# A change to a kernel

A Trainium2 kernel in raw Bass. Each change is traced through the code before it is run; then its result is given, and at the end why.

## The inputs

From the reference program:

~~~python
D_MODEL = 1024
BATCH = 1
SEQ = 1024
DEPTH = 1
GRID_W = 64
CTX_LEN = 256
MIX_WIDTH = D_MODEL
ATTN_WIDTH = D_MODEL // 2
HEAD_DIM = 64
N_Q_HEADS = ATTN_WIDTH // HEAD_DIM
N_KV_HEADS = 2
GQA_GROUP = N_Q_HEADS // N_KV_HEADS
WINDOW = 128
BLOCK = 128
CONV_WIDTH_CH = MIX_WIDTH - ATTN_WIDTH
CONV_KERNEL = 31
FFN_HIDDEN = 2816
FFN_CONV = 3
ROPE_BASE = 10000.0
ROPE_AXIS_DIM = HEAD_DIM // 2
NORM_EPS = 1e-6
NEG_INF = -1e30
Q_COLS = N_Q_HEADS * HEAD_DIM
KV_COLS = N_KV_HEADS * HEAD_DIM
GLU_COLS = 2 * CONV_WIDTH_CH
IN_COLS = Q_COLS + 2 * KV_COLS + GLU_COLS
kernel_name = "hybrid_window_gqa_conformer_convffn_dit_layer"
_drawn_inputs = setup_inputs
def setup_inputs(seed: int = 0) -> dict:
    key = jax.random.key(seed)
    ks = jax.random.split(key, 24)
    f32 = jnp.float32
    def nrm(k, shape, scale):
        return jax.random.normal(k, shape, f32) * scale
    L = DEPTH
    return {
        "x": nrm(ks[0], (BATCH, SEQ, D_MODEL), 1.0),
        "c": nrm(ks[1], (BATCH, D_MODEL), 1.0),
        "ctx": nrm(ks[2], (BATCH, CTX_LEN, D_MODEL), 1.0),
        "c_ctx": nrm(ks[3], (D_MODEL,), 1.0),
        "w_mod": nrm(ks[4], (L, D_MODEL, 6 * D_MODEL), 0.5 * D_MODEL ** -0.5),
        "b_mod": nrm(ks[5], (L, 6 * D_MODEL), 0.02),
        "norm_mix_w": 1.0 + nrm(ks[6], (L, D_MODEL), 0.02),
        "w_in": nrm(ks[7], (L, D_MODEL, IN_COLS), D_MODEL ** -0.5),
        "q_norm_w": 1.0 + nrm(ks[8], (L, HEAD_DIM), 0.02),
        "k_norm_w": 1.0 + nrm(ks[9], (L, HEAD_DIM), 0.02),
        "sink_logit": nrm(ks[10], (L, N_Q_HEADS), 0.5),
        "conv_w": nrm(ks[11], (L, CONV_KERNEL, CONV_WIDTH_CH), CONV_KERNEL ** -0.5),
        "conv_b": nrm(ks[12], (L, CONV_WIDTH_CH), 0.02),
        "conv_norm_w": 1.0 + nrm(ks[13], (L, CONV_WIDTH_CH), 0.02),
        "conv_norm_b": nrm(ks[14], (L, CONV_WIDTH_CH), 0.02),
        "w_out": nrm(ks[15], (L, MIX_WIDTH, D_MODEL), MIX_WIDTH ** -0.5),
        "norm_ffn_w": 1.0 + nrm(ks[16], (L, D_MODEL), 0.02),
        "w_up": nrm(ks[17], (L, D_MODEL, 2 * FFN_HIDDEN), D_MODEL ** -0.5),
        "ffn_conv_w": nrm(ks[18], (L, FFN_CONV, 2 * FFN_HIDDEN), FFN_CONV ** -0.5),
        "ffn_conv_b": nrm(ks[19], (L, 2 * FFN_HIDDEN), 0.02),
        "w_down": nrm(ks[20], (L, FFN_HIDDEN, D_MODEL), FFN_HIDDEN ** -0.5),
    }
def setup_inputs(seed=0):
    import zlib
    import numpy as np
    out = dict(_drawn_inputs(seed))
    spreads = {}
    factors = {'ctx': 4.848,
     'b_mod': 2.882,
     'norm_mix_w': 8.0,
     'q_norm_w': 8.0,
     'k_norm_w': 8.0,
     'sink_logit': 8.0,
     'conv_b': 21.568,
     'conv_norm_w': 31.651,
     'conv_norm_b': 31.278,
     'norm_ffn_w': 8.0,
     'ffn_conv_b': 8.0}
    for name, (base, spread) in spreads.items():
        noise = np.random.default_rng([zlib.crc32(name.encode()), seed]).standard_normal(out[name].shape)
        drawn = base * np.exp(spread * noise) if base else spread * noise
        out[name] = jnp.asarray(drawn.astype(out[name].dtype))
    for name, factor in factors.items():
        out[name] = (out[name] * factor).astype(out[name].dtype)
    return out
~~~

## The kernel

This version passes the check below. Parts that the changes do not touch are left out, as marked.

~~~python
import math
from contextlib import ExitStack
import concourse.bass as bass
from concourse import mybir
F32 = mybir.dt.float32
F32R = mybir.dt.float32r
ALU = mybir.AluOpType
ACT = mybir.ActivationFunctionType
AX = mybir.AxisListType
P = 128
D = 1024
T = 1024
CTX = 256
KT = D // P
# ... lines 15 to 18 left out
NH = 8
NG = 2
GQ = NH // NG
# ... lines 22 to 24 left out
CC = 512
CTL = CC // P
TAPS = 31
# ... lines 28 to 34 left out
C_C, C_CTX, C_NMIX, C_NFFN, C_BMOD = 0, 8, 16, 24, 32
# ... lines 36 to 40 left out
N_COLS = C_CONVW + CTL * TAPS
# ... lines 42 to 44 left out
    def at(self, kib, name, shape, dt=F32):
        return self.nc.alloc_sbuf_tensor_at(name, shape, dt, offset=self.base + int(kib * 1024))
def build(nc, x, c, ctx, c_ctx, w_mod, b_mod, norm_mix_w, w_in, q_norm_w, k_norm_w, sink_logit,
# ... lines 48 to 50 left out
    with es:
        mem = Memory(nc, 16512)
        at = mem.at
        ps = es.enter_context(nc.psum_tensor("ps", [P, 8, HALF], F32))
# ... lines 55 to 57 left out
        wo_in = [sem(f"wo_in{i}") for i in range(4)]
# ... lines 59 to 62 left out
        ones = at(1, "ones", [P, P])
        mask_prev = at(1.5, "mask_prev", [P, P], F32R)
        mask_next = at(2, "mask_next", [P, P], F32R)
        cols = at(2.5, "cols", [P, N_COLS])
        scal = at(4.25, "scal", [P, 256])
        g1b = at(5.5, "g1b", [P, D])
        g2b = at(9.5, "g2b", [P, D])
# ... lines 70 to 74 left out
        nat = scal[:, 0:16].rearrange("p (k two) -> p k two", two=2)
# ... lines 76 to 80 left out
        mod2 = scal[:, 84:100]
# ... lines 82 to 87 left out
        def f(ap):
            return ap.bitcast(F32)
# ... lines 90 to 98 left out
        with ExitStack() as s1:
# ... lines 100 to 150 left out
            def _(pe):
# ... lines 152 to 154 left out
                for v, n in enumerate((N_A, 4 * FT, 4 * FT, TAPS * CTL)):
# ... lines 156 to 167 left out
                def mod_item(k):
# ... lines 169 to 171 left out
                    for j in range(16):
                        last = pe.matmul(ps[:, 7, 2 * j:2 * j + 2], wm[:, k % NV, j * P:(j + 1) * P], nat[:, k, :],
                                         start=(k == 0 and j == 0), stop=(k == KT - 1), skip_group_check=True)
# ... lines 175 to 194 left out
            def _(act):
# ... lines 196 to 200 left out
                act.activation(nat[:, :, 0], cols[:, C_C:C_C + KT], ACT.Silu).then_inc(silu_done, 1)
                act.activation(nat[:, :, 1], cols[:, C_CTX:C_CTX + KT], ACT.Silu).then_inc(silu_done, 1)
# ... lines 203 to 210 left out
                for n in range(2 * KT):
                    hh, k = divmod(n, KT)
                    act.wait_ge(xT, n + 1)
                    act.activation(xnT[:, k, hh * HALF:(hh + 1) * HALF], ps[:, n % 7, :], ACT.Copy).then_inc(xT_out, 1)
# ... lines 215 to 222 left out
                for k in range(KT):
                    act.wait_ge(h_mod, k + 1)
                    act.activation(hx[:, k, 0, :], xnT[:, k, :], ACT.Copy).then_inc(h_hi, 1)
                act.wait_ge(hc_mod, KT)
                act.activation(hcx[:, :, 0, :], hc32[:], ACT.Copy).then_inc(hc_hi, 1)
            @block.vector
            def _(dve):
                dve.wait_ge(vecT, 1)
                dve.tensor_copy(cols[:], ps[:, 7, 0:N_COLS]).then_inc(cols_done, 1)
                dve.wait_ge(sq_done, TT + CT)
                dve.tensor_scalar(ss, ss, 1.0 / D, EPS, ALU.mult, ALU.add).then_inc(ms_done, 1)
# ... lines 234 to 236 left out
                for t in range(TT + CT):
                    v = xs[:, t, :] if t < TT else cx[:, t - TT, :]
                    dve.tensor_scalar(v, v, rst[:, t:t + 1], None, ALU.mult).then_inc(xn_done, 1)
                for i, c0 in enumerate((C_FW0, C_FW1, C_FW2, C_FB)):
                    for g in range(2):
                        dve.tensor_copy(ffs[:, :, 4 * g + i], cols[:, c0 + g * FT:c0 + (g + 1) * FT]).then_inc(ffs_done, 1)
                dve.wait_ge(row_in, 48)
                dve.tensor_scalar(sinks[:, 1, :], sinks[:, 0, :], -1.0, None, ALU.mult).then_inc(ffs_done, 1)
                dve.wait_ge(mod_mm, KT)
                m = ps[:, 7, 0:32].rearrange("p (j two) -> p j two", two=2)
                for i, dst in enumerate((modl, modc)):
                    dve.tensor_tensor(out=dst, in0=m[:, :, i], in1=cols[:, C_BMOD:C_BMOD + 16], op=ALU.add).then_inc(mod_done, 1)
                dve.wait_ge(mod_done, 2)
                for src, dst in ((modl, A1), (modc, Ac)):
                    dve.scalar_tensor_tensor(out=dst, in0=src[:, 8:16], scalar=1.0, in1=cols[:, C_NMIX:C_NMIX + KT],
                                             op0=ALU.add, op1=ALU.mult).then_inc(ab_done, 1)
                dve.wait_ge(ab_done, 2)
                dve.wait_ge(xT_out, 2 * KT)
                def low(k):
                    dve.wait_ge(h_hi, k + 1)
                    dve.tensor_tensor(out=hx[:, k, 1, :], in0=xnT[:, k, :], in1=f(hx[:, k, 0, :]), op=ALU.subtract).then_inc(h_lo, 1)
                for k in range(KT):
                    dve.tensor_scalar(xnT[:, k, :], xnT[:, k, :], A1[:, k:k + 1], modl[:, k:k + 1], ALU.mult, ALU.add).then_inc(h_mod, 1)
# ... lines 260 to 263 left out
                dve.tensor_tensor(out=hcx[:, :, 1, :], in0=hc32[:], in1=f(hcx[:, :, 0, :]), op=ALU.subtract).then_inc(h_lo, 1)
        UW = T + 2 * PAD
        u = at(18, "u", [P, CTL, UW])
        cacc = at(34.75, "cacc", [P, CTL, T])
# ... lines 268 to 276 left out
        POOL_CT = CTL - 2
        DVE_CT = [ct for ct in range(CTL) if ct != POOL_CT]
        NGL = 2 * CTL
        with ExitStack() as s2:
# ... lines 281 to 291 left out
            def _(sp):
                for n in range(NGL):
                    if n:
                        sp.wait_ge(gw_lo, n)
                    sp.dma_start(gw_raw[:], win[:, :, glu_col(n):glu_col(n) + P]).then_inc(gw_in, 16)
                    if n >= 2:
                        sp.wait_ge(qw_lo, n - 1)
                    sp.dma_start(qw_raw[:, n % 2, :], w_in[0, n * P:(n + 1) * P, 0:QKV]).then_inc(qw_in[n % 2], 16)
            @block.tensor
            def _(pe):
# ... lines 302 to 316 left out
                for m in range(CT + TT):
                    b = 2 * (m % 4)
                    pe.wait_ge(u_done, 3 if m < 2 else CTL)
# ... lines 320 to 335 left out
            def _(act):
                def split_glu(n):
# ... lines 338 to 340 left out
                    act.activation(gwh[:, n % 2], gw_raw[:], ACT.Copy).then_inc(gw_hi, 1)
                def split_qkv(k):
                    act.wait_ge(qw_in[k % 2], 16 * (k // 2 + 1))
                    act.activation(qwh[:, k, :], qw_raw[:, k % 2, :], ACT.Copy).then_inc(qw_hi, 1)
# ... lines 345 to 349 left out
                for n in range(NGL):
                    act.wait_ge(gl_mm, n + 1)
                    if n % 2 == 0:
                        ct, b = n // 2, 2 * (n % 4)
                        act.activation(u[:, ct, PAD:PAD + T], ps[:, b:b + 2, :].rearrange("p b n -> p (b n)"),
# ... lines 355 to 358 left out
                for m in range(CT + TT):
                    b = 2 * (m % 4)
                    act.wait_ge(qkv_mm, m + 1)
                    if m >= CT:
                        act.activation(qraw[:, m - CT, :], ps[:, b, :], ACT.Copy)
                    act.activation(kvraw[:, m, :], ps[:, b + 1, 0:KVC], ACT.Copy).then_inc(qkv_out, 1)
            @block.gpsimd
            def _(pool):
                pool.memset(u[:], 0.0).then_inc(pad_done, 1)
                ct = POOL_CT
                pool.wait_ge(u_done, ct + 1)
                for i in range(TAPS):
                    w = cols[:, C_CONVW + i * CTL + ct:C_CONVW + i * CTL + ct + 1]
                    if i == 0:
                        pool.tensor_scalar(cacc[:, ct, :], u[:, ct, 0:T], w, cols[:, C_CONVB + ct:C_CONVB + ct + 1],
                                           ALU.mult, ALU.add).then_inc(ptap_add, 1)
                        continue
                    if i > 1:
                        pool.wait_ge(ptap_add, i)
                    pool.tensor_scalar(ptmp[:], u[:, ct, i:i + T], w, 1.0, ALU.mult, ALU.mult).then_inc(ptap_mul, 1)
                    pool.wait_ge(ptap_mul, i)
                    pool.wait_ge(ptap_add, i)
                    pool.tensor_tensor(out=cacc[:, ct, :], in0=cacc[:, ct, :], in1=ptmp[:], op=ALU.add).then_inc(ptap_add, 1)
            @block.vector
            def _(dve):
                def split_glu(n):
                    dve.wait_ge(gw_hi, n + 1)
                    dve.tensor_tensor(out=gwl[:, n % 2], in0=gw_raw[:], in1=f(gwh[:, n % 2]), op=ALU.subtract).then_inc(gw_lo, 1)
                def split_qkv(k):
                    dve.wait_ge(qw_hi, k + 1)
                    dve.tensor_tensor(out=qwl[:, k, :], in0=qw_raw[:, k % 2, :], in1=f(qwh[:, k, :]), op=ALU.subtract).then_inc(qw_lo, 1)
                done = [0]
                def taps(count):
                    for _ in range(count):
                        if done[0] == len(DVE_CT) * TAPS:
                            return
                        ct, i = DVE_CT[done[0] // TAPS], done[0] % TAPS
                        w = cols[:, C_CONVW + i * CTL + ct:C_CONVW + i * CTL + ct + 1]
                        if i == 0:
                            dve.wait_ge(u_done, ct + 1)
                            ins = dve.tensor_scalar(cacc[:, ct, :], u[:, ct, 0:T], w, cols[:, C_CONVB + ct:C_CONVB + ct + 1],
                                                    ALU.mult, ALU.add)
                        else:
                            dve.wait_ge(tap_done, done[0])
                            ins = dve.scalar_tensor_tensor(out=cacc[:, ct, :], in0=u[:, ct, i:i + T], scalar=w,
                                                           in1=cacc[:, ct, :], op0=ALU.mult, op1=ALU.add)
# ... lines 405 to 409 left out
                for n in range(NGL):
# ... lines 411 to 413 left out
                    if n % 2 == 1:
                        ct, b = n // 2, 2 * (n % 4)
                        dve.wait_ge(gate_done, ct + 1)
                        dve.wait_ge(gl_mm, n + 1)
                        dve.tensor_tensor(out=u[:, ct, PAD:PAD + T], in0=ps[:, b:b + 2, :].rearrange("p b n -> p (b n)"),
                                          in1=u[:, ct, PAD:PAD + T], op=ALU.mult).then_inc(u_done, 1)
# ... lines 420 to 438 left out
        with ExitStack() as s3:
# ... lines 440 to 448 left out
            def _(sp):
                sp.dma_start(cs[:], rope.rearrange("w (t p) d -> p w t d", p=P)).then_inc(cs_in, 16)
            @block.scalar
            def _(act):
# ... lines 453 to 460 left out
                for r in range(2):
                    act.activation(kst[:, :, :, 0, r * HD:(r + 1) * HD], ko[:], ACT.Copy).then_inc(k_hi, 1)
                def q_high(t):
# ... lines 464 to 466 left out
                    act.activation(qst[t % 2][:, :, 0, :], h3(qa[:, t % 2, :]), ACT.Copy).then_inc(q_hi, 1)
                q_high(0)
                for n in range(NK):
                    act.wait_ge(qkT, n + 1)
                    act.activation(kT[:, :, :, n * P:(n + 1) * P],
                                   ps[:, n % 8, :].rearrange("p (g v k) -> p g v k", g=NG, v=2), ACT.Copy).then_inc(qkT_out, 1)
                for t in range(TT):
                    if t + 1 < TT:
                        q_high(t + 1)
                    for hh in range(2):
                        n = NK + 2 * t + hh
                        act.wait_ge(qkT, n + 1)
                        act.activation(qT[:, 4 * hh:4 * hh + 4, t * P:(t + 1) * P],
                                       ps[:, n % 8, :].rearrange("p (h k) -> p h k", h=4), ACT.Copy).then_inc(qkT_out, 1)
            @block.gpsimd
            def _(pool):
                for t in range(TT):
# ... lines 484 to 489 left out
                    for half in range(2):
                        for a in range(2):
                            last = pool.tensor_tensor(out=b4[:, a::2, half, :], in0=a4[:, a::2, 1 - half, :],
                                                      in1=sn[:, a:a + 1, half, :].to_broadcast([P, NH, 16]), op=ALU.mult)
                            last.then_inc(q_sin, 1)
            @block.vector
            def _(dve):
                dve.wait_ge(cs_in, 16)
                sn = cs[:, 1].rearrange("p t (a x d) -> p t a x d", a=2, x=2)
                for i in range(2):
                    dve.tensor_tensor(out=tabs[:, 2 * i], in0=cs[:, 0], in1=qkw[:, i:i + 1, :].to_broadcast([P, TT, HD]),
                                      op=ALU.mult).then_inc(tab_done, 1)
                    w4 = qkw[:, i, :].rearrange("p (a x d) -> p a x d", a=2, x=2)
                    dst = tabs[:, 2 * i + 1].rearrange("p t (a x d) -> p t a x d", a=2, x=2)
                    for half in range(2):
                        for a in range(2):
                            dve.tensor_tensor(out=dst[:, :, a, half, :], in0=sn[:, :, a, half, :],
                                              in1=w4[:, a:a + 1, 1 - half, :].to_broadcast([P, TT, 16]), op=ALU.mult).then_inc(tab_done, 1)
# ... lines 508 to 510 left out
                dve.tensor_reduce(out=msq[:, :, NH:NH + NG], in_=sqk[:], axis=AX.X, op=ALU.add).then_inc(sum_done, 1)
                for t in range(TT):
                    dve.wait_ge(sq_q, t + 1)
                    dve.tensor_reduce(out=msq[:, CT + t, 0:NH], in_=h3(sqq[:, t % 2, :]), axis=AX.X, op=ALU.add).then_inc(sum_done, 1)
                dve.wait_ge(tab_done, 12)
                dve.wait_ge(sum_done, TT + 1)
                dve.tensor_scalar(msq[:], msq[:], 1.0 / HD, EPS, ALU.mult, ALU.add).then_inc(ms3, 1)
# ... lines 518 to 520 left out
                dve.tensor_tensor(out=ka[:], in0=kraw, in1=msq[:, :, NH:NH + NG].unsqueeze(3).to_broadcast([P, NK, NG, HD]),
                                  op=ALU.mult).then_inc(k_norm, 1)
                def q_normed(t):
                    if t >= 2:
                        dve.wait_ge(q_lo, t - 1)
                    dve.tensor_tensor(out=h3(qa[:, t % 2, :]), in0=h3(qraw[:, t, :]),
                                      in1=msq[:, CT + t, 0:NH].unsqueeze(2).to_broadcast([P, NH, HD]), op=ALU.mult).then_inc(q_norm, 1)
# ... lines 528 to 530 left out
                dve.tensor_tensor(out=ko[:, 0:CT], in0=ka[:, 0:CT], in1=qkw[:, 1:2, :].unsqueeze(1).to_broadcast([P, CT, NG, HD]),
                                  op=ALU.mult).then_inc(k_rot, 1)
                dve.tensor_tensor(out=ko[:, CT:], in0=ka[:, CT:], in1=tabs[:, 2].unsqueeze(2).to_broadcast([P, TT, NG, HD]),
                                  op=ALU.mult).then_inc(k_mul, 1)
# ... lines 535 to 537 left out
                for g in range(NG):
                    for half in range(2):
                        dve.tensor_tensor(out=kb5[:, CT:, g, :, half, :], in0=ka5[:, CT:, g, :, 1 - half, :], in1=sk[:, :, :, half, :],
                                          op=ALU.mult).then_inc(k_mul, 1)
                dve.wait_ge(k_mul, 5)
                dve.tensor_tensor(out=ko[:, CT:], in0=ko[:, CT:], in1=kb[:, CT:], op=ALU.add).then_inc(k_rot, 1)
                def q_rotate(t):
                    dve.wait_ge(q_sin, 4 * (t + 1))
                    dve.tensor_tensor(out=h3(qa[:, t % 2, :]), in0=h3(qa[:, t % 2, :]), in1=tabs[:, 0, t:t + 1, :].to_broadcast([P, NH, HD]),
                                      op=ALU.mult).then_inc(q_cos, 1)
                    dve.wait_ge(q_cos, t + 1)
                    dve.tensor_tensor(out=qa[:, t % 2, :], in0=qa[:, t % 2, :], in1=qb[:, t % 2, :], op=ALU.add).then_inc(q_rot, 1)
                q_rotate(0)
                for r in range(2):
                    dve.wait_ge(k_hi, r + 1)
                    dve.tensor_tensor(out=kst[:, :, :, 1, r * HD:(r + 1) * HD], in0=ko[:], in1=f(kst[:, :, :, 0, r * HD:(r + 1) * HD]),
                                      op=ALU.subtract).then_inc(k_lo, 1)
                for t in range(TT):
                    dve.wait_ge(q_hi, t + 1)
                    dve.tensor_tensor(out=qst[t % 2][:, :, 1, :], in0=h3(qa[:, t % 2, :]), in1=f(qst[t % 2][:, :, 0, :]),
                                      op=ALU.subtract).then_inc(q_lo, 1)
# ... lines 559 to 570 left out
                    else:
                        t, hh = divmod(n - NK, 2)
                        pe.wait_ge(q_lo, t + 1)
                        src = [qst[t % 2][:, 4 * hh + j].rearrange("p v d -> p (v d)") for j in range(4)]
                    for j in range(4):
                        last = pe.transpose(ps[:, n % 8, j * P:(j + 1) * P].bitcast(F32R), src[j], identr[:])
                    last.then_inc(qkT, 1)
# ... lines 578 to 607 stand in the diff
            mean_mm, cent, sq5, var_mm, eps_done, sqrt5, rec5, scaled, silu5, u_hi, u_lo = (
                sem4(n) for n in ("mean_mm", "cent", "sq5", "var_mm", "eps_done", "sqrt5", "rec5", "scaled", "silu5", "u_hi", "u_lo"))
            block = s4.enter_context(nc.Block())
# ... lines 611 to 655 stand in the diff
            @block.tensor
            def _(pe):
                def scores(n, hl):
                    i, g, kts = head_steps(n)
                    hh = GQ * n + hl
                    b = 2 * (hh % 2)
                    if hh >= 2:
                        pe.wait_ge(exp_done, hh - 1)
                    q = qT[:, GQ * g + hl, i * P:(i + 1) * P]
# ... lines 665 to 680 left out
                def turn(n, j):
                    it = first_item[n] + j
                    if j == 0:
                        pe.wait_ge(exp_done, GQ * (n + 1))
                    if it >= 2:
                        pe.wait_ge(pt_out, it - 1)
                    for hl in range(GQ):
                        last = pe.transpose(ps[:, 4 + it % 2, hl * P:(hl + 1) * P], pbuf[n % 2][:, hl, j * P:(j + 1) * P], ident[:])
                    last.then_inc(pt_T, 1)
                def values(n, j):
                    i, g, kts = head_steps(n)
                    it = first_item[n] + j
                    if j == 0 and n:
                        pe.wait_ge(on_done, n)
                    pe.wait_ge(pt_out, it + 1)
                    for hl in range(GQ):
                        last = pe.matmul(ps[:, 6, hl * HD:(hl + 1) * HD], pt[:, it % NPT, hl * P:(hl + 1) * P], vraw[:, kts[j], g, :],
                                         start=(j == 0 and hl == 0), stop=(j == len(kts) - 1), skip_group_check=True)
                    last.then_inc(pv_mm, 1)
                def turn_outputs(n):
                    pe.wait_ge(on_done, n + 1)
                    bank_read(n + 1)
                    for r in range(2):
                        last = pe.transpose(ps[:, 7, r * P:(r + 1) * P], on[:, r * P:(r + 1) * P], ident[:])
                    last.then_inc(oT, 1)
                def mean_of(buf, hh, signal):
# ... lines 707 to 719 stand in the diff
                    if n in (0, 1):
                        if n:
                            pe.wait_ge(cent, CTL)
                        mean_of(cacc, n, mean_mm)
# ... lines 724 to 739 stand in the diff
                for n in range(NGRP):
                    m = len(key_tiles(n // NG))
                    for j in range(m):
# ... lines 743 to 756 stand in the diff
                turn_outputs(NGRP - 1)
            def score_ap(hh, w):
                b = 2 * (hh % 2)
                return ps[:, b:b + 2, :].rearrange("p b n -> p (b n)")[:, 0:w]
            @block.scalar
            def _(act):
                def exps(n, hl):
                    hh = GQ * n + hl
                    w = P * len(key_tiles(n // NG))
                    act.wait_ge(negm_done, hh + 1)
                    if hl == 0 and n >= 2:
                        act.wait_ge(pt_T, first_item[n - 1])
                    act.activation(pbuf[n % 2][:, hl, 0:w], score_ap(hh, w), ACT.Exp, scale=SCALE,
                                   bias=st[n % 2][:, 1, hl:hl + 1], accum_out=st[n % 2][:, 2, hl:hl + 1]).then_inc(exp_done, 1)
                def output_high(n):
                    i, g = divmod(n, NG)
                    act.wait_ge(oT, n + 1)
                    act.activation(hx[:, 2 * g:2 * g + 2, 0, i * P:(i + 1) * P],
                                   ps[:, 7, 0:2 * P].rearrange("p (r q) -> p r q", r=2), ACT.Copy).then_inc(o_hi, 1)
                def beside(n):
                    if n in (0, 1):
                        hh = n
                        for ct in range(CTL):
                            act.wait_ge(cent, CTL * hh + ct + 1)
                            act.activation(sqc[:, ct, half(hh)], cacc[:, ct, half(hh)], ACT.Square).then_inc(sq5, 1)
                    elif n == 4:
                        act.wait_ge(eps_done, 2)
                        act.activation(rstd[:], rstd[:], ACT.Sqrt).then_inc(sqrt5, 1)
                for hl in range(GQ):
                    exps(0, hl)
                for n in range(NGRP):
                    i, g, kts = head_steps(n)
# ... lines 789 to 801 stand in the diff
                act.wait_ge(var_mm, 2)
                for ct in range(CTL):
                    act.wait_ge(scaled, CTL)
                    act.activation(cacc[:, ct, :], cacc[:, ct, :], ACT.Silu, scale=cols[:, C_CNW + ct:C_CNW + ct + 1],
                                   bias=cols[:, C_CNB + ct:C_CNB + ct + 1]).then_inc(silu5, 1)
                output_high(NGRP - 1)
                for ct in range(CTL):
                    act.wait_ge(silu5, ct + 1)
                    act.activation(hx[:, CTL + ct, 0, :], cacc[:, ct, :], ACT.Copy).then_inc(u_hi, 1)
                    r, hh = divmod(ct, 2)
                    act.wait_ge(row_mm, 4)
                    act.activation((g1b, g2b)[r][:, half(hh)], ps[:, 2 * r + hh, :], ACT.Copy).then_inc(row_out, 1)
            @block.vector
            def _(dve):
                def maxima(n, hl):
                    hh = GQ * n + hl
# ... lines 818 to 822 left out
                    h = GQ * (n % NG) + hl
                    dve.tensor_scalar(s[:, 1, hl:hl + 1], s[:, 0, hl:hl + 1], -SCALE, sinks[:, 1, h:h + 1],
                                      ALU.mult, ALU.min).then_inc(negm_done, 1)
                def output_low(n):
                    i, g = divmod(n, NG)
                    dve.wait_ge(o_hi, n + 1)
                    dve.tensor_tensor(out=hx[:, 2 * g:2 * g + 2, 1, i * P:(i + 1) * P],
                                      in0=ps[:, 7, 0:2 * P].rearrange("p (r q) -> p r q", r=2),
                                      in1=f(hx[:, 2 * g:2 * g + 2, 0, i * P:(i + 1) * P]), op=ALU.subtract).then_inc(o_lo, 1)
                def beside(n):
                    if n in (0, 1):
                        hh = n
                        dve.wait_ge(mean_mm, n + 1)
                        for ct in range(CTL):
                            dve.tensor_tensor(out=cacc[:, ct, half(hh)], in0=cacc[:, ct, half(hh)], in1=ps[:, 7, :],
                                              op=ALU.subtract).then_inc(cent, 1)
                    elif n in (2, 3):
                        hh = n - 2
                        dve.wait_ge(var_mm, n - 1)
                        dve.tensor_scalar(rstd[:, half(hh)], ps[:, 7, :], EPS, None, ALU.add).then_inc(eps_done, 1)
                    elif n in (5, 6, 7, 8):
                        q = slice((n - 5) * CTX, (n - 4) * CTX)
# ... lines 845 to 858 stand in the diff
                    i, g, kts = head_steps(n)
                    s = st[n % 2]
                    dve.wait_ge(negm_done, GQ * (n + 1))
                    dve.tensor_tensor(out=s[:, 3, :], in0=sinks[:, 0, GQ * g:GQ * (g + 1)], in1=s[:, 1, :], op=ALU.add).then_inc(arg_done, 1)
                    for j in range(len(kts)):
                        if n + 1 < NGRP and j < GQ:
# ... lines 865 to 870 left out
                    dve.wait_ge(exp_done, GQ * (n + 1))
                    dve.tensor_tensor(out=s[:, 2, :], in0=s[:, 2, :], in1=s[:, 3, :], op=ALU.add).then_inc(den_done, 1)
                    dve.wait_ge(den_done, n + 1)
                    dve.reciprocal(s[:, 2, :], s[:, 2, :]).then_inc(rec_done, 1)
                    dve.wait_ge(rec_done, n + 1)
                    dve.wait_ge(pv_mm, first_item[n + 1])
                    if n:
                        dve.wait_ge(oT, n)
# ... lines 879 to 885 stand in the diff
                for ct in range(CTL):
                    dve.wait_ge(u_hi, ct + 1)
                    dve.tensor_tensor(out=hx[:, CTL + ct, 1, :], in0=cacc[:, ct, :], in1=f(hx[:, CTL + ct, 0, :]), op=ALU.subtract).then_inc(u_lo, 1)
        NXT = 4
        woh = at(51, "woh", [P, KT, D], F32R)
        wol = at(83, "wol", [P, KT, D], F32R)
        xt = at(34.75, "xt", [P, NXT, D])
        hm = at(115, "hm", [P, 2, KT, P])
        gm = at(123, "gm", [P, 2, D])
        up_raw = at(131, "up_raw", [P, 2, KT, P])
        wup = w_up[0].rearrange("(k p) n -> p k n", p=P)
        with ExitStack() as s5:
            sem5 = lambda n: s5.enter_context(nc.semaphore(n))
            wo_hi, wo_lo, xt_in = sem5("wo_hi"), sem5("wo_lo"), [sem5(f"xt_in{i}") for i in range(NXT)]
            wo_mm, gated, x1_done, x1_out = sem5("wo_mm"), sem5("gated"), sem5("x1_done"), sem5("x1_out")
            ssq, ms5, sq2, r5, xn5, xT5, mod5, h2_hi, h2_lo = (
                sem5(n) for n in ("ssq", "ms5", "sq2", "r5", "xn5", "xT5", "mod5", "h2_hi", "h2_lo"))
# ... lines 903 to 912 stand in the diff
                    sp.dma_start(xt[:, t % NXT, :], x[0, t * P:(t + 1) * P, :]).then_inc(xt_in[t % NXT], 16)
                for g in range(2):
                    sp.dma_start(up_raw[:, g], wup[:, :, g * FF:g * FF + P]).then_inc(up_in[g], 16)
            @block.gpsimd
            def _(pool):
                for t in range(TT):
# ... lines 919 to 922 left out
            def _(pe):
                def project(t, k):
# ... lines 925 to 927 left out
                    for v in range(2):
                        a = hx[:, k, v, t * P:(t + 1) * P]
                        for lo in range(2 - v):
                            for hh in range(2):
                                last = pe.matmul(ps[:, b + hh, :], a, (woh, wol)[lo][:, k, hh * HALF:(hh + 1) * HALF],
# ... lines 933 to 943 left out
                for k in range(KT):
                    pe.wait_ge(wo_lo, k + 1)
                    for t in range(2):
                        project(t, k)
                for t in range(2, TT):
                    for k in range(KT):
                        project(t, k)
                    turn(t - 2)
                for t in range(TT - 2, TT):
                    turn(t)
# ... lines 954 to 961 stand in the diff
                        act.wait_ge(h2_lo, t - 1)
                    act.activation(hm[:, t % 2].rearrange("p k n -> p (k n)"), xt[:, t % NXT, :], ACT.Square,
                                   accum_out=ss2[:, t:t + 1]).then_inc(ssq, 1)
                    act.wait_ge(ms5, t + 1)
                    act.activation(ss2[:, t:t + 1], ss2[:, t:t + 1], ACT.Sqrt).then_inc(sq2, 1)
                def modulate(t):
                    act.wait_ge(xT5, t + 1)
                    b = 2 * (t % 2)
                    for k in range(KT):
                        ins = act.activation(hm[:, t % 2, k, :], ps[:, b + k // 4, (k % 4) * P:(k % 4 + 1) * P], ACT.Identity,
                                             scale=A2[:, k:k + 1], bias=mod2[:, k:k + 1])
                    ins.then_inc(mod5, 1)
                    act.wait_ge(mod5, t + 1)
                    act.activation(hx[:, :, 0, t * P:(t + 1) * P], hm[:, t % 2], ACT.Copy).then_inc(h2_hi, 1)
                for t in range(TT):
                    square(t)
                    if t:
                        modulate(t - 1)
                modulate(TT - 1)
            @block.vector
            def _(dve):
# ... lines 983 to 989 stand in the diff
                    dve.wait_ge(wo_mm, t + 1)
                    dve.tensor_tensor(out=gm[:, t % 2], in0=both(b), in1=g1b[:], op=ALU.mult).then_inc(gated, 1)
                    dve.wait_ge(xt_in[t % NXT], 16 * (t // NXT + 1))
                    dve.wait_ge(gated, t + 1)
                    dve.tensor_tensor(out=v, in0=v, in1=gm[:, t % 2], op=ALU.add).then_inc(x1_done, 1)
                    dve.wait_ge(ssq, t + 1)
                    dve.tensor_scalar(ss2[:, t:t + 1], ss2[:, t:t + 1], 1.0 / D, EPS, ALU.mult, ALU.add).then_inc(ms5, 1)
# ... lines 997 to 1000 left out
                    dve.tensor_scalar(v, v, rs2[:, t:t + 1], None, ALU.mult).then_inc(xn5, 1)
                def low(t):
                    dve.wait_ge(h2_hi, t + 1)
                    dve.tensor_tensor(out=hx[:, :, 1, t * P:(t + 1) * P], in0=hm[:, t % 2], in1=f(hx[:, :, 0, t * P:(t + 1) * P]),
                                      op=ALU.subtract).then_inc(h2_lo, 1)
# ... lines 1006 to 1015 left out
        with ExitStack() as s6:
# ... lines 1017 to 1030 left out
            def _(sp):
                for s in range(2):
                    sp.dma_start(dn_raw[:, s, :], w_down[0, s * P:(s + 1) * P, 0:HALF]).then_inc(dn_in[s], 16)
                with sp.Fori(1, FT) as j:
                    for g in range(2):
                        sp.wait_ge(up_lo, 2 * j + g - 1)
                        sp.dma_start(up_raw[:, g], wup[:, :, bass.ds(g * FF + j * P, P)]).then_inc(up_in[g], 16)
# ... lines 1038 to 1058 left out
            def _(act):
                def split(j, g, first):
# ... lines 1061 to 1063 left out
                    act.activation(uph[:, g], up_raw[:, g], ACT.Copy).then_inc(up_hi, 1)
# ... lines 1065 to 1086 left out
            def _(dve):
                def split(j, g):
                    dve.wait_ge(up_hi, 2 * j + g + 1)
                    dve.tensor_tensor(out=upl[:, g], in0=up_raw[:, g], in1=f(uph[:, g]), op=ALU.subtract).then_inc(up_lo, 1)
                def body(j, s, first, final, last=False):
                    dve.tensor_scalar(ffcur[s].unsqueeze(1), ffs[:, bass.ds(j, 1), :], 1.0, None, ALU.mult).then_inc(cur_done, 1)
                    dve.wait_ge(cur_done, j + 1)
                    for g in range(2):
# ... lines 1095 to 1098 left out
                        dve.scalar_tensor_tensor(out=y[:, g, 1:T], in0=p[:, 0:T - 1], scalar=ffcur[s][:, 4 * g:4 * g + 1],
                                                 in1=y[:, g, 1:T], op0=ALU.mult, op1=ALU.add).then_inc(left_tap, 1)
                        dve.wait_ge(left_tap, 2 * j + g + 1)
                        dve.scalar_tensor_tensor(out=y[:, g, 0:T - 1], in0=p[:, 1:T], scalar=ffcur[s][:, 4 * g + 2:4 * g + 3],
                                                 in1=y[:, g, 0:T - 1], op0=ALU.mult, op1=ALU.add).then_inc(side_taps, 1)
                    dve.wait_ge(act_done, j + 1)
                    dve.wait_ge(side_taps, 2 * j + 2)
                    dve.tensor_tensor(out=hid[:, bass.ds(j, 1), :], in0=y[:, 0:1, :], in1=y[:, 1:2, :], op=ALU.mult).then_inc(hid_done, 1)
# ... lines 1107 to 1119 left out
        x1 = at(143, "x1", [P, TT, D])
        gout = at(175, "gout", [P, TT, HALF])
        with ExitStack() as s7:
# ... lines 1123 to 1140 left out
            def _(sp):
                sp.dma_start(x1[:], x1_dram.rearrange("(t p) d -> p t d", p=P)).then_inc(x1_in, 16)
                def body(n, k, half, s, kind):
                    if early(kind, half):
                        return
                    sp.wait_ge(dn_lo, n - 1)
                    sp.dma_start(dn_raw[:, s, :], w_down[0, bass.ds(k * P, P), half * HALF:(half + 1) * HALF]).then_inc(dn_in[s], 16)
                steps(sp, body)
            @block.tensor
            def _(pe):
                def body(n, k, half, s, kind):
                    pe.wait_ge(dn_lo, n + 1)
                    pe.wait_ge(a_lo, n + 1)
                    for t in range(TT):
# ... lines 1155 to 1162 left out
                        elif t == TT - 1:
# ... lines 1164 to 1176 left out
            def _(act):
                def body(n, k, half, s, kind):
                    act.wait_ge(dn_in[s], 8 * (n - s) + 16)
                    wait_step_done(act, n, half, kind, k)
                    act.activation(dnh[:, s, :], dn_raw[:, s, :], ACT.Copy).then_inc(dn_hi, 1)
                steps(act, body)
            @block.vector
            def _(dve):
                def drain(half):
                    for t in range(TT):
# ... lines 1187 to 1189 left out
                        dve.tensor_tensor(out=gout[:, t, :], in0=ps[:, t, :], in1=g2b[:, half * HALF:(half + 1) * HALF],
                                          op=ALU.mult).then_inc(bank_out, 1)
                def body(n, k, half, s, kind):
                    wait_step_done(dve, n, half, kind, k)
                    dve.tensor_scalar(ah[:, s:s + 1, :], hid[:, bass.ds(k, 1), :], 1.0, None, ALU.mult).then_inc(a_hi, 1)
                    dve.wait_ge(dn_hi, n + 1)
                    dve.tensor_tensor(out=dnl[:, s, :], in0=dn_raw[:, s, :], in1=f(dnh[:, s, :]), op=ALU.subtract).then_inc(dn_lo, 1)
                    dve.wait_ge(a_hi, n + 1)
                    dve.tensor_tensor(out=al[:, s:s + 1, :], in0=hid[:, bass.ds(k, 1), :], in1=f(ah[:, s:s + 1, :]),
                                      op=ALU.subtract).then_inc(a_lo, 1)
# ... lines 1200 to 1214 left out
            def _(pool):
                pool.wait_ge(x1_in, 16)
                for half in range(2):
                    for t in range(TT):
                        pool.wait_ge(bank_out, half * TT + t + 1)
                        v = gout[:, t, :]
                        pool.tensor_tensor(out=v, in0=v, in1=x1[:, t, half * HALF:(half + 1) * HALF], op=ALU.add).then_inc(res_done, 1)
# ... lines 1222 to 1233 left out
INPUTS = ["x", "c", "ctx", "c_ctx", "w_mod", "b_mod", "norm_mix_w", "w_in", "q_norm_w", "k_norm_w", "sink_logit",
          "conv_w", "conv_b", "conv_norm_w", "conv_norm_b", "w_out", "norm_ffn_w", "w_up", "ffn_conv_w",
          "ffn_conv_b", "w_down"]
def kernel(**inputs):
# ... lines 1238 to 1246 left out
    args.append(nc.dram_tensor("out_latent", (1, T, D), F32, kind="ExternalOutput").ap())
# ... lines 1248 to 1250 left out
~~~

## The check

Each version is built for the chip and then run in the instruction-level simulator with its race detector on. The run must end, and the outputs must be finite and agree with the reference within bounds. A version can fail by a data race, a semaphore race, a deadlock, NaN or inf, wrong values, a read of memory that it has not written, or a refusal by the build. The simulator fills memory that was never written with NaN and refuses most reads of bytes that still belong to an earlier tile.

## Change 1, to the kernel above

~~~diff
--- before.py
+++ after.py
@@ -578,30 +578,29 @@
         SW = CTX + 3 * P
         NGRP = 2 * TT
         NPT = 3
-        wm2 = at(18, "wm2", [P, 4, D])
+        NW = 4
+        wm2 = at(18, "wm2", [P, NW, D])
         pbuf = [at(129, "p0", [P, GQ, SW]), at(83, "p1", [P, GQ, SW])]
         pt = at(93, "pt", [P, NPT, HALF])
         on = at(15, "on", [P, GQ * HD])
         sqc = at(175, "sqc", [P, CTL, T])
         rstd = at(191, "rstd", [P, T])
+        shift2, scale2 = at(195, "shift2", [P, D]), at(199, "scale2", [P, D])
         st = [scal[:, 144 + 16 * i:160 + 16 * i].rearrange("p (s h) -> p s h", s=4) for i in range(2)]
         wo_raw = at(18, "wo_raw", [P, 4, D])
         def key_tiles(i):
             return [0, 1] + [CT + j for j in (i - 1, i, i + 1) if 0 <= j < TT]
-        def wo_slot(k):
-            return (k + 2) % 4
         first_item = [0]
         for n in range(NGRP):
             first_item.append(first_item[-1] + len(key_tiles(n // NG)))
-        G_SECTIONS = (2, 5)
-        C_SECTIONS = (3, 4)
-        COL_GRP = NGRP // 2
+        SECTIONS = [(2, g1b), (3, shift2), (4, scale2), (5, g2b)]
+        NMOD = len(SECTIONS) * KT
         with ExitStack() as s4:
             sem4 = lambda n: s4.enter_context(nc.semaphore(n))
-            col_in, wrow_in = [sem4("col_in0"), sem4("col_in1")], [sem4("wrow_in0"), sem4("wrow_in1")]
-            zero_done, brow_in, row_acc, row_mul, row_mm, row_out = (
-                sem4(n) for n in ("zero_done", "brow_in", "row_acc", "row_mul", "row_mm", "row_out"))
-            col_mm, col_acc, a2_done = sem4("col_mm"), sem4("col_acc"), sem4("a2_done")
+            wm2_in = [sem4(f"wm2_in{i}") for i in range(NW)]
+            zero_done, brow_in, mod_mul, mod_acc, row_mm, row_out = (
+                sem4(n) for n in ("zero_done", "brow_in", "mod_mul", "mod_acc", "row_mm", "row_out"))
+            col_mm, col_add, a2_done = sem4("col_mm"), sem4("col_add"), sem4("a2_done")
             qk_mm, max_done, negm_done, exp_done = sem4("qk_mm"), sem4("max_done"), sem4("negm_done"), sem4("exp_done")
             arg_done, sexp_done, den_done, rec_done = (sem4(n) for n in ("arg_done", "sexp_done", "den_done", "rec_done"))
             pt_T, pt_out, pv_mm, on_done, oT, o_hi, o_lo = (sem4(n) for n in ("pt_T", "pt_out", "pv_mm", "on_done", "oT", "o_hi", "o_lo"))
@@ -611,45 +610,41 @@
             half = lambda hh: slice(hh * HALF, (hh + 1) * HALF)
             @block.sync
             def _(sp):
-                def load_columns(n):
-                    k = n % KT
-                    sp.dma_start(wm2[:, n % 2, :], w_mod[0, k * P:(k + 1) * P, C_SECTIONS[n // KT] * D:(C_SECTIONS[n // KT] + 1) * D]
-                                 ).then_inc(col_in[n % 2], 16)
-                for n in range(2):
-                    load_columns(n)
-                for n in range(2 * KT):
-                    if n >= 2:
-                        sp.wait_ge(row_acc, n - 1)
-                    k = n % KT
-                    sp.dma_start(wm2[:, 2 + n % 2, :], w_mod[0, k * P:(k + 1) * P, G_SECTIONS[n // KT] * D:(G_SECTIONS[n // KT] + 1) * D]
-                                 ).then_inc(wrow_in[n % 2], 16)
-                    if n == 1:
+                for n in range(NMOD):
+                    if n >= NW:
+                        sp.wait_ge(mod_acc, n - NW + 1)
+                    sec, k = SECTIONS[n // KT][0], n % KT
+                    sp.dma_start(wm2[:, n % NW, :], w_mod[0, k * P:(k + 1) * P, sec * D:(sec + 1) * D]).then_inc(wm2_in[n % NW], 16)
+                    if n == NW - 1:
                         sp.wait_ge(zero_done, 2)
-                        for r in range(2):
-                            sp.dma_start((g1b, g2b)[r][0:1, :], b_mod[0:1, G_SECTIONS[r] * D:(G_SECTIONS[r] + 1) * D]).then_inc(brow_in, 16)
-                sp.wait_ge(row_acc, 2 * KT)
-                for k in range(2):
-                    sp.dma_start(wo_raw[:, wo_slot(k), :], w_out[0, k * P:(k + 1) * P, :]).then_inc(wo_in[wo_slot(k)], 16)
-                for n in range(2, 2 * KT):
-                    sp.wait_ge(col_mm, n // 2)
-                    load_columns(n)
+                        for sec, dst in (SECTIONS[0], SECTIONS[3]):
+                            sp.dma_start(dst[0:1, :], b_mod[0:1, sec * D:(sec + 1) * D]).then_inc(brow_in, 16)
+                for k in range(4):
+                    sp.wait_ge(mod_acc, NMOD - 3 + k)
+                    sp.dma_start(wo_raw[:, k, :], w_out[0, k * P:(k + 1) * P, :]).then_inc(wo_in[k], 16)
             @block.gpsimd
             def _(pool):
-                for r in range(2):
-                    pool.memset((g1b, g2b)[r][:], 0.0).then_inc(zero_done, 1)
-                for n in range(2 * KT):
-                    k, dst, w = n % KT, (g1b, g2b)[n // KT], wm2[:, 2 + n % 2, :]
-                    pool.wait_ge(wrow_in[n % 2], 16 * (n // 2 + 1))
-                    pool.tensor_scalar(w, w, nat[:, k, 0:1], 1.0, ALU.mult, ALU.mult).then_inc(row_mul, 1)
-                    pool.wait_ge(row_mul, n + 1)
+                for dst in (g1b, g2b):
+                    pool.memset(dst[:], 0.0).then_inc(zero_done, 1)
+                muls = 0
+                for n in range(NMOD):
+                    k, dst, w = n % KT, SECTIONS[n // KT][1], wm2[:, n % NW, :]
+                    pool.wait_ge(wm2_in[n % NW], 16 * (n // NW + 1))
+                    if n == 3 * KT:
+                        pool.wait_ge(rec5, 4)
+                        for ct in range(CTL):
+                            pool.tensor_tensor(out=cacc[:, ct, :], in0=cacc[:, ct, :], in1=rstd[:], op=ALU.mult).then_inc(scaled, 1)
+                    if k == 0 and dst in (shift2, scale2):
+                        pool.tensor_scalar(dst[:], w, nat[:, k, 0:1], 1.0, ALU.mult, ALU.mult).then_inc(mod_acc, 1)
+                        continue
+                    pool.tensor_scalar(w, w, nat[:, k, 0:1], 1.0, ALU.mult, ALU.mult).then_inc(mod_mul, 1)
+                    muls += 1
+                    pool.wait_ge(mod_mul, muls)
                     if n == 0:
                         pool.wait_ge(brow_in, 32)
                     else:
-                        pool.wait_ge(row_acc, n)
-                    pool.tensor_tensor(out=dst[:], in0=dst[:], in1=w, op=ALU.add).then_inc(row_acc, 1)
-                pool.wait_ge(rec5, 4)
-                for ct in range(CTL):
-                    pool.tensor_tensor(out=cacc[:, ct, :], in0=cacc[:, ct, :], in1=rstd[:], op=ALU.mult).then_inc(scaled, 1)
+                        pool.wait_ge(mod_acc, n)
+                    pool.tensor_tensor(out=dst[:], in0=dst[:], in1=w, op=ALU.add).then_inc(mod_acc, 1)
             def head_steps(n):
                 i, g = divmod(n, NG)
                 return i, g, key_tiles(i)
@@ -707,13 +702,6 @@
                     for ct in range(CTL):
                         last = pe.matmul(ps[:, 7, :], meanw[:], buf[:, ct, half(hh)], start=(ct == 0), stop=(ct == CTL - 1))
                     last.then_inc(signal, 1)
-                def mod_columns(n):
-                    for r in range(2):
-                        pe.wait_ge(col_in[r], 16 * (n + 1))
-                        for j in range(KT):
-                            last = pe.matmul(ps[:, 7, j:j + 1], wm2[:, r, j * P:(j + 1) * P], nat[:, (2 * n + r) % KT, 0:1],
-                                             start=(r == 0 and j == 0), stop=(r == 1), skip_group_check=True)
-                    last.then_inc(col_mm, 1)
                 def beside(n):
                     if n >= 2:
                         pe.wait_ge(o_lo, n - 1)
@@ -724,16 +712,12 @@
                     elif n in (2, 3):
                         pe.wait_ge(sq5, CTL * (n - 1))
                         mean_of(sqc, n - 2, var_mm)
-                    elif n >= COL_GRP:
-                        mod_columns(n - COL_GRP)
                 def bank_read(n):
                     if n in (0, 1):
                         pe.wait_ge(cent, CTL * (n + 1))
                     elif n in (2, 3):
                         pe.wait_ge(eps_done, n - 1)
-                    elif COL_GRP <= n < NGRP:
-                        pe.wait_ge(col_acc, n - COL_GRP + 1)
-                    elif n == NGRP:
+                    if n >= 2:
                         pe.wait_ge(o_lo, n - 1)
                 for hl in range(GQ):
                     scores(0, hl)
@@ -743,14 +727,20 @@
                         if n + 1 < NGRP and j < GQ:
                             scores(n + 1, j)
                         turn(n, j)
-                        if j == 1:
+                        if j == 1 and n < 4:
                             beside(n)
                         if j == 3 and n:
                             turn_outputs(n - 1)
                         if j:
                             values(n, j - 1)
                     values(n, m - 1)
-                pe.wait_ge(row_acc, 2 * KT)
+                for c, dst in enumerate((shift2, scale2)):
+                    pe.wait_ge(mod_acc, (2 + c) * KT)
+                    pe.wait_ge(pt_out, first_item[NGRP])
+                    for j in range(KT):
+                        last = pe.matmul(ps[:, 4, c * KT + j:c * KT + j + 1], dst[:, j * P:(j + 1) * P], ones[:, 0:1], start=True, stop=True)
+                last.then_inc(col_mm, 1)
+                pe.wait_ge(mod_acc, NMOD)
                 for r in range(2):
                     for hh in range(2):
                         pe.matmul(ps[:, 2 * r + hh, :], ones[:], (g1b, g2b)[r][:, half(hh)], start=True, stop=True).then_inc(row_mm, 1)
@@ -789,13 +779,13 @@
                     act.wait_ge(arg_done, n + 1)
                     act.activation(st[n % 2][:, 3, :], st[n % 2][:, 3, :], ACT.Exp).then_inc(sexp_done, 1)
                     for j in range(len(kts)):
-                        if n + 1 < NGRP and j < GQ:
-                            exps(n + 1, j)
                         it = first_item[n] + j
                         act.wait_ge(pt_T, it + 1)
                         if it >= NPT:
                             act.wait_ge(pv_mm, it - NPT + 1)
                         act.activation(pt[:, it % NPT, :], ps[:, 4 + it % 2, :], ACT.Copy).then_inc(pt_out, 1)
+                        if n + 1 < NGRP and j < GQ:
+                            exps(n + 1, j)
                         if j == 3 and n:
                             output_high(n - 1)
                     beside(n)
@@ -845,14 +835,6 @@
                         if n == 5:
                             dve.wait_ge(sqrt5, 1)
                         dve.reciprocal(rstd[:, q], rstd[:, q]).then_inc(rec5, 1)
-                    if n >= COL_GRP:
-                        c = n - COL_GRP
-                        m = mod2[:, c // 4 * KT:(c // 4 + 1) * KT]
-                        b = C_BMOD + C_SECTIONS[c // 4] * KT
-                        dve.wait_ge(col_mm, c + 1)
-                        if c % 4:
-                            dve.wait_ge(col_acc, c)
-                        dve.tensor_tensor(out=m, in0=ps[:, 7, 0:KT], in1=m if c % 4 else cols[:, b:b + KT], op=ALU.add).then_inc(col_acc, 1)
                 for hl in range(GQ):
                     maxima(0, hl)
                 for n in range(NGRP):
@@ -879,7 +861,9 @@
                     dve.tensor_tensor(out=on[:].rearrange("p (h d) -> p h d", h=GQ),
                                       in0=ps[:, 6, 0:GQ * HD].rearrange("p (h d) -> p h d", h=GQ),
                                       in1=s[:, 2, :].unsqueeze(2).to_broadcast([P, GQ, HD]), op=ALU.mult).then_inc(on_done, 1)
-                dve.wait_ge(col_acc, KT)
+                dve.wait_ge(col_mm, 1)
+                dve.tensor_tensor(out=mod2, in0=ps[:, 4, 0:2 * KT], in1=cols[:, C_BMOD + 3 * KT:C_BMOD + 5 * KT], op=ALU.add).then_inc(col_add, 1)
+                dve.wait_ge(col_add, 1)
                 dve.scalar_tensor_tensor(out=A2, in0=mod2[:, KT:], scalar=1.0, in1=cols[:, C_NFFN:C_NFFN + KT],
                                          op0=ALU.add, op1=ALU.mult).then_inc(a2_done, 1)
                 output_low(NGRP - 1)
@@ -903,10 +887,9 @@
             block = s5.enter_context(nc.Block())
             @block.sync
             def _(sp):
-                for k in range(2, KT):
-                    if k >= 4:
-                        sp.wait_ge(wo_lo, k - 3)
-                    sp.dma_start(wo_raw[:, wo_slot(k), :], w_out[0, k * P:(k + 1) * P, :]).then_inc(wo_in[wo_slot(k)], 16)
+                for k in range(4, KT):
+                    sp.wait_ge(wo_lo, k - 3)
+                    sp.dma_start(wo_raw[:, k % 4, :], w_out[0, k * P:(k + 1) * P, :]).then_inc(wo_in[k % 4], 16)
                 for t in range(TT):
                     if t >= NXT:
                         sp.wait_ge(xT5, t - NXT + 1)
@@ -954,8 +937,8 @@
             @block.scalar
             def _(act):
                 for k in range(KT):
-                    act.wait_ge(wo_in[wo_slot(k)], 16 * (k // 4 + 1))
-                    act.activation(woh[:, k, :], wo_raw[:, wo_slot(k), :], ACT.Copy).then_inc(wo_hi, 1)
+                    act.wait_ge(wo_in[k % 4], 16 * (k // 4 + 1))
+                    act.activation(woh[:, k, :], wo_raw[:, k % 4, :], ACT.Copy).then_inc(wo_hi, 1)
                 def square(t):
                     act.wait_ge(x1_done, t + 1)
                     if t >= 2:
@@ -983,7 +966,7 @@
                 both = lambda b: ps[:, b:b + 2, :].rearrange("p b n -> p (b n)")
                 for k in range(KT):
                     dve.wait_ge(wo_hi, k + 1)
-                    dve.tensor_tensor(out=wol[:, k, :], in0=wo_raw[:, wo_slot(k), :], in1=f(woh[:, k, :]), op=ALU.subtract).then_inc(wo_lo, 1)
+                    dve.tensor_tensor(out=wol[:, k, :], in0=wo_raw[:, k % 4, :], in1=f(woh[:, k, :]), op=ALU.subtract).then_inc(wo_lo, 1)
                 def residual(t):
                     b = 4 + 2 * (t % 2)
                     v = xt[:, t % NXT, :]
~~~

### Trace

1. The diff, in order.
   - Setup: `wm2` becomes `NW = 4` uniform slots at 18 KiB. `shift2` and `scale2` are new at 195 and 199 KiB. `wo_slot` goes and `SECTIONS`/`NMOD` (32) come. The semaphores become `wm2_in[4]`, `mod_mul`, `mod_acc`, `col_add`.
   - sync: one load loop of 32, the bias rows, then four `wo_raw` loads.
   - gpsimd: 32 multiply/add items over four destinations; the `scaled` work moves to n = 24.
   - tensor: `mod_columns` goes, `bank_read` changes, `beside` runs only for n < 4, and 16 column matmuls into bank 4 are added.
   - scalar: `exps(n + 1, j)` moves behind the `pt` copy.
   - vector: the `col_acc` work goes; one add from bank 4 into `mod2` is added.
   - Next block: `wo_slot(k)` becomes `k % 4`.

2. Space. `scale2` ends at 203 KiB, or 207872 + 16512 = 224384 bytes. The Trainium skill (SBUF) gives 224 KiB active per partition, 229376 bytes, so it fits. `rstd` is 191 to 195 and `sqc` 175 to 191, so neither is touched.

3. Does 195 to 203 hold something live? The allocation of `hx` is left out. In the next block `xt`, `woh`, `wol`, `hm`, `gm` and `up_raw` fill 34.75 to 139 almost without a gap. `hx` holds 8·2·1024·4 = 64 KiB, which fits at 143 to 207. Then `hx[:, 6, 1]` and `hx[:, 7, 0]` are exactly `shift2` and `scale2`. The attention outputs write k = 0..3 only. `hx[:, 7, 0]` is written by scalar at ct = 3, after `act.wait_ge(row_mm, 4)` has been passed at ct = 0. The row matmuls follow the column matmuls on TensorE, and the skill (TensorE) says matmuls complete in program order. So the last reads of `shift2` and `scale2` precede that write. The vector write of `hx[:, 6, 1]` waits `u_hi` 3, which scalar raises after that same `row_mm` wait. The placement is an inference from sizes, and the suspicion closes under it.

4. Load slots. Item n uses slot n % 4. Loads 0..3 go at once. Load 4 waits `mod_acc` 1 (item 0 added), load 12 waits 9 (item 8, the direct write), load 31 waits 28 (item 27). The pool waits `wm2_in[n % 4]` for 16·(n//4 + 1): item 0 wants 16, item 12 wants 64, item 31 wants 128. Each slot has its own semaphore with one DMA in flight, so no partial count mixes.

5. Bias rows. After load 3, sync waits `zero_done` 2 and then writes row 0 of `g1b` and `g2b`, adding 32 to `brow_in`. The pool waits 32 at n = 0, after both memsets have been issued. No cycle exists, and waiting for the full 32 covers both DMAs.

6. Pool counts. Items 0..7 raise `mod_mul` to 8. Item 8 writes `shift2` directly and does not count. Item 9 makes `muls` 9 and waits 9. Item 16 is direct; item 17 makes 16. The adds wait `mod_acc` n: item 9 waits 9, which includes item 8's write; item 24 waits 24. First reads of `shift2` and `scale2` therefore follow their first writes.

7. Can item 8's increment be mistaken for item 7's, as item 8 has no wait on `mod_acc`? Sync for load 11 waits `mod_acc` 8, freeing slot 3. Both increments come from the Pool queue. The skill says GPSIMD is strict FIFO per Q7 and an instruction completes only when all eight cores have finished. Each core finishes item 7 before item 8, so the eighth increment is item 7's. Items 7 and 8 also share no bytes. This closes by in-order completion on each core.

8. `scaled` at n = 24. It waits `rec5` 4, produced by vector groups 5..8. Those need `sqrt5` and `eps_done`, never `mod_acc`. Vector's wait on `col_mm` comes after its loop and needs only `mod_acc` 24, reached before the `rec5` wait. No cycle.

9. Bank 7 without the column work. `turn_outputs(n - 1)` calls `bank_read(n)`. For n = 1 it waits `cent` 8. For n = 2 and 3 it waits `eps_done` n − 1 and `o_lo` n − 1. For n = 9 it waits `o_lo` 8, meaning output 7 is read. For the last it waits `o_lo` 15. Every earlier reader of bank 7 is covered. The old `beside` imposed the same `o_lo` wait earlier, at j = 1, so the new wait is not tighter.

10. Scalar reordering. Group 0, j = 0: TensorE does `scores(1, 0)` (hh = 4, wants `exp_done` 3), then `turn(0, 0)` (wants 4, from the preamble). Scalar copies item 0 and then runs head 4. At j = 2, `scores(1, 2)` wants `exp_done` 5, which is head 4, issued after copy 0. At j = 3, `scores(1, 3)` wants 6, after copy 1, whose transpose precedes it. Copy 3 wants `pv_mm` 1, from `values(0, 0)` at j = 1. In a middle group `turn(n, 0)` wants 4(n + 1), whose last exp follows copy (n − 1, 3), already transposed in group n − 1. In group 15 no exps remain. No wait points forward.

11. Do the reordered exps overwrite live data? `pbuf` reuse waits `pt_T` of the whole group two back. The `st` row is guarded by `negm_done`, raised by vector after the earlier group's `on` multiply in its queue. Both still hold. Vector lines 865 to 870 are left out and unaltered.

12. Column matmuls. `mod_acc` 16 completes `shift2`, 24 completes `scale2`. `pe.wait_ge(pt_out, first_item[NGRP])` means scalar has read all of banks 4 and 5. Sixteen matmuls, K = 128, write `ps[:, 4, 0..15]`. Each has `start=True`: the skill (PSUM) says this clears bits, not data, so earlier columns remain, and none accumulates. Each column sums `dst[:, jP..]` over partitions against `ones[:, 0:1]`, giving the needed dot product, fp32 on both sides.

13. Vector waits `col_mm` 1, raised by the last matmul. The add takes one PSUM and one SBUF input. Biases are columns 24..39 of `b_mod`, sections 3 and 4, in the order shift, scale. `mod2[:, KT:]` is then scale for `A2`, read after `col_add` 1. TensorE next writes banks 0..3 and 7, so nothing meets the bank 4 read.

14. Row matmuls wait `mod_acc` 32. Banks 0..3 are free because `turn(15, 0)` waited `exp_done` 64. Both rows were accumulated by the pool with the bias in partition 0.

15. `wo_raw` slot k is the same bytes as `wm2` slot k. The load waits `mod_acc` 29 + k, the end of item 28 + k, which used slot k. Next block: k = 4 waits `wo_lo` 1 and uses slot 0, and scalar waits `wo_in[0]` 32. All readers use `k % 4`, in step.

16. Weighing. No fault has been found. The riskiest new access is the pair `shift2`/`scale2` over the likely bytes of `hx[:, 6, 1]` and `hx[:, 7, 0]`; `act.wait_ge(row_mm, 4)` closes it. The remaining doubt is the left-out allocations and how the detector treats item 8's unchained increment. The forecast is that the version passes.

Verdict before the run: it passes the check (chance of passing: 88 in 100).

### Result

The version passed the check.

## Why change 1 passed

A near version failed with a data race:

~~~text
RaceCondition: Single-core race (core 0)
WRITE(wo_raw_2371) without proper synchronization with prior op WRITE(wo_raw_2371) that updates wo_in2 to 16, but this WRITE only waited on wo_in2 >= 0. Both are SDMA packets (numbered per (queue, engine) ring, over the whole run, in the order their producers registered them): prior is packets on HWDGE queue of SP (qSPDynamicHW) engines 0,1,2,3,4,5,6,7,8,9,10,11,12,13,14,15 (#77 on engine 0); current is packets on HWDGE queue of SP (qSPDynamicHW) engines 0,1,2,3,4,5,6,7,8,9,10,11,12,13,14,15 (#79 on engine 0): same ring (engine 0), but no packet from #77 up to (not including) #79 carries DMB o [cut]
[cut]
~~~

From that version to this one:

~~~diff
--- before.py
+++ after.py
@@ -888,7 +888,6 @@
             @block.sync
             def _(sp):
-                for k in range(2, KT):
-                    if k >= 4:
-                        sp.wait_ge(wo_lo, k - 3)
+                for k in range(4, KT):
+                    sp.wait_ge(wo_lo, k - 3)
                     sp.dma_start(wo_raw[:, k % 4, :], w_out[0, k * P:(k + 1) * P, :]).then_inc(wo_in[k % 4], 16)
                 for t in range(TT):
~~~

The easiest place to break is the handover of `wo_raw` between two blocks. The first sync block now loads all four slots with `for k in range(4)`, each load behind `sp.wait_ge(mod_acc, NMOD - 3 + k)`. The next must therefore begin at `for k in range(4, KT)`, each load behind `sp.wait_ge(wo_lo, k - 3)`. For k = 4, `wo_lo` 1 means vector has finished with slot 0. That needed `wo_hi` 1, which needed `wo_in[0]` at 16. The load of k = 7 waits for 4 in the same way.

The near version kept `range(2, KT)` and waited only `if k >= 4`. It sent k = 2 and 3 into slots 2 and 3 a second time, with no wait. The message shows this for slot 2: the prior write takes `wo_in2` to 16, and the new write waited only for `wo_in2 >= 0`. Packets #77 and #79 are likely the two loads of k = 2, with the first load of k = 3 between them.

The deciding rule is in the message: of two DMAs from the sync engine that write the same bytes, the second needs a wait from which the first one's completion follows. The Trainium skill's DMA page agrees that a shared queue does not order two DMAs. The repeat would also lift `wo_in[2]` to 32, the count that scalar takes as k = 6 landed (not run).

On a chip. No chip run of this version is shown, and a pass in the simulator leaves that open.

The trace in hindsight. The forecast was right. Step 15 decided it: each first load waits `mod_acc` 29 + k, k = 4 waits `wo_lo` 1, and scalar then wants `wo_in[0]` at 32. All three recount correctly. It did not remark that the start of `range(4, KT)` must match the four loads already made, and step 16 ranked a different access as riskiest.

Step 3 rested on a guess at the left-out allocation of `hx`. Step 11 left unprinted vector lines aside. The pass shows that no fault was reported from the overlap in step 3 or the unchained `mod_acc` increment of item 8 in step 7. It does not confirm where `hx` lies.

To carry over. When a change moves some of a buffer's loads into an earlier block, check that the later loop starts at the first index not yet loaded, and that every reload of a slot waits for the last reader of that slot.
